# A change to a kernel

A Trainium2 kernel in Tile for eight cores. Each change is traced through the code before it is run; then its result is given, and at the end why.

## The inputs

From the reference program:

~~~python
D_MODEL = 2048
BATCH = 1
SEQ = 256
DEPTH = 1
CHUNK = 64
M_WIDTH = D_MODEL // 2
R_WIDTH = D_MODEL - M_WIDTH
M_HEADS = 4
M_HEAD_DIM = M_WIDTH // M_HEADS
R_BLOCKS = 8
R_BLOCK_DIM = R_WIDTH // R_BLOCKS
CONV_WIDTH = 4
LRU_C = 8.0
N_GROUPS = 4
EXPERTS_PER_GROUP = 8
N_EXPERTS = N_GROUPS * EXPERTS_PER_GROUP
TOP_K = 2
D_EXPERT = D_MODEL // 4
MOE_BLOCK = 128
EPS = 1e-6
IN_SPLITS = [M_WIDTH, M_WIDTH, M_WIDTH, M_WIDTH, M_HEADS, M_HEADS, R_WIDTH, R_WIDTH]
IN_WIDTH = sum(IN_SPLITS)
kernel_name = 'hybrid_mlstm_rglru_hmoe_block'
_first_inputs = setup_float32
_narrow_inputs = setup_float32
~~~

The reference program's inputs, by name, type and shape, before any split over the cores:

~~~text
x: bfloat16 [1, 256, 2048]
c: bfloat16 [1, 2048]
w_ada: bfloat16 [1, 2048, 12288]
b_ada: bfloat16 [1, 12288]
w_in: bfloat16 [1, 2048, 6152]
b_gates: bfloat16 [1, 8]
conv_qk: bfloat16 [1, 4, 2048]
mh_norm_g: bfloat16 [1, 1024]
lru_conv_w: bfloat16 [1, 4, 1024]
lru_conv_b: bfloat16 [1, 1024]
w_lru_a: bfloat16 [1, 8, 128, 128]
b_lru_a: bfloat16 [1, 1024]
w_lru_x: bfloat16 [1, 8, 128, 128]
b_lru_x: bfloat16 [1, 1024]
lru_lambda: bfloat16 [1, 1024]
lru_norm_g: bfloat16 [1, 1024]
w_out: bfloat16 [1, 2048, 2048]
w_group: bfloat16 [1, 2048, 4]
b_group: bfloat16 [1, 4]
w_router: bfloat16 [1, 2048, 32]
b_router: bfloat16 [1, 32]
w_e_gate: bfloat16 [1, 32, 2048, 512]
w_e_up: bfloat16 [1, 32, 2048, 512]
w_e_down: bfloat16 [1, 32, 512, 2048]
final_g: bfloat16 [2048]
~~~

## The kernel

This version passes the check below. Parts that the changes do not touch are left out, as marked.

~~~python
import numpy as np
from contextlib import ExitStack
from concourse import bass, mybir
BF = mybir.dt.bfloat16
F32 = mybir.dt.float32
I32 = mybir.dt.int32
OP = mybir.AluOpType
AF = mybir.ActivationFunctionType
AX = mybir.AxisListType
A4 = ("core_a", "core_b")
A8 = ("core_a", "core_b", "hbm")
ALL = [list(range(8))]
EPS = 1e-6
LN64 = 4.1588830833596715
def input_shard_spec():
    return {
        "mh_norm_g": (None, A4),
        "lru_conv_w": (None, None, A4),
        "lru_conv_b": (None, A4),
        "b_lru_a": (None, A4),
        "b_lru_x": (None, A4),
        "lru_lambda": (None, A4),
# ... lines 23 to 30 left out
def kernel(tc, ins, outs):
    nc = tc.nc
    V, S, G, T, Y = nc.vector, nc.scalar, nc.gpsimd, nc.tensor, nc.sync
    NU = 5
    NF = 12
    tab = np.zeros((8, 192), np.float32)
    for r in range(8):
# ... lines 38 to 45 left out
        tab[r, 180:185] = [1, -12.5, 12.5, 1, 1]
    sel_tab = nc.inline_tensor(tab)
    with tc.sbuf_pool(name="cst", bufs=1) as cst, tc.sbuf_pool(name="wring", bufs=11) as wring, \
            tc.sbuf_pool(name="big", bufs=3) as big, tc.sbuf_pool(name="sm", bufs=2) as sm, \
            tc.psum_pool(name="pa", bufs=4) as pa, tc.psum_pool(name="pb", bufs=4) as pb:
        def bank(pool=pb):
            return pool.tile([128, 512], F32, name="bank")
        def wtile():
            return wring.tile([128, 4096], BF, name="w")
        def bigt(dt=BF):
            return big.tile([128, 4096], BF, name="bigt")
        cT = cst.tile([128, 16], BF, name="cT")
        Y.dma_start(out=cT[:], in_=ins["c"][0].rearrange("(p a) -> p a", a=16))
        x_sb = big.tile([128, 2, 2048], BF, name="bigt")
        xv = ins["x"][0].rearrange("(t p) c -> p t c", p=128)
        Y.dma_start(out=x_sb[:, 0], in_=xv[:, 0])
        Y.dma_start(out=x_sb[:, 1], in_=xv[:, 1])
        pid = nc.partition_id()
        h4 = pid // 2
        par = pid % 2
        ag1 = cst.tile([128, 8, 4], F32, name="ag1")
        agh = cst.tile([128, 8, 42], F32, name="agh")
        yall = cst.tile([128, 8, 2, 256], BF, name="yall")
        x1all = cst.tile([128, 8, 2, 256], BF, name="x1all")
        lgall = cst.tile([128, 8, 2, 37], F32, name="lgall")
        rs = yall
        fin = x1all
        fss = cst.tile([128, 8, 2], F32, name="fss")
        stream = []
        def dep(inst, other, sync=False):
            tc.add_manual_dep(inst.ins, other.ins.name, mybir.DependencyInfo(mybir.DependencyClass.Sync if sync else mybir.DependencyClass.NoSync, mybir.DependencyReason.DATA), reason="order")
        def bulk1(out, in_, free=False, **kw):
            if free:
                Y.dma_start(out=out, in_=in_, **kw)
                return
            d = Y.dma_start(out=out, in_=in_, **kw)
            if len(stream) >= 4:
                dep(d, stream[-4], True)
            stream.append(d)
        def bulk(out, in_, split, n=4, **kw):
            for q in range(n):
                if split == 1 and out.shape[1] == 2 and n == 4:
                    o, i = out[:, q // 2, (q % 2) * 1024:(q % 2 + 1) * 1024], in_[:, q // 2, (q % 2) * 1024:(q % 2 + 1) * 1024]
                else:
                    w = out.shape[1] // n
                    o, i = out[:, q * w:(q + 1) * w], in_[:, q * w:(q + 1) * w]
                bulk1(o, i, **kw)
        def table(name, after):
            p = S.preload_act_table_set(name)
            if after is not None:
                dep(p, after)
            return p
        brow2 = cst.tile([2, 256], BF, name="brow2")
        prow = cst.tile([14, 256], BF, name="prow")
        cq = ins["conv_qk"][0].rearrange("j (g c) -> j g c", g=2)
        Y.dma_start(out=prow[0:4, :], in_=cq[:, 0, bass.ds(h4 * 256, 256)])
        idf = cst.tile([128, 128], F32, name="idf")
        G.memset(idf[:], 0.0)
        G.affine_select(out=idf[:], in_=idf[:], compare_op=OP.not_equal, fill=1.0, base=0, pattern=[[-1, 128]], channel_multiplier=1)
        brow = cst.tile([6, 256], BF, name="brow")
        G.dma_start(out=brow[:], in_=ins["b_ada"][0].rearrange("(s r c) -> s r c", s=6, r=8)[:, bass.ds(pid, 1), :].rearrange("s r c -> s (r c)"))
        G.dma_start(out=brow2[:], in_=ins["b_ada"][0].rearrange("(s h r c) -> s h r c", s=6, h=4, r=2)[5, bass.ds(h4, 1)].rearrange("h r c -> (h r) c"))
        G.dma_start(out=prow[4:8, :], in_=cq[:, 1, bass.ds(h4 * 256, 256)])
        for i, n in enumerate(["mh_norm_g", "lru_conv_b", "b_lru_a", "b_lru_x", "lru_lambda", "lru_norm_g"]):
            G.dma_start(out=prow[8 + i:9 + i, :], in_=ins[n][:])
        G.dma_start(out=prow[0:4, :], in_=ins["lru_conv_w"][0], cond=par > 0)
        wav = ins["w_ada"][0].rearrange("(p a) (s r c) -> p a s r c", p=128, s=6, r=8)
        wada = {}
        def load_ada(s):
            t = wtile()
            v = t[:].rearrange("p (a c) -> p a c", c=256)
            bulk(v, wav[:, :, s, bass.ds(pid, 1), :].rearrange("p a r c -> p a (r c)"), 8)
            wada[s] = v
        load_ada(1)
        load_ada(0)
        wr = cst.tile([128, 2, 36], BF, name="wr")
        bg = cst.tile([1, 8], BF, name="bg")
        brt = cst.tile([1, 36], BF, name="brt")
        fgr = cst.tile([1, 256], BF, name="fgr")
        G.dma_start(out=fgr[:], in_=ins["final_g"][:].unsqueeze(0))
        wlr = cst.tile([128, 2, 2, 128], BF, name="wlr")
        oh = cst.tile([128, 192], F32, name="oh")
        xsh = cst.tile([128, 2, 256], BF, name="xsh")
        wiv = ins["w_in"][0].rearrange("(a p) c -> p a c", p=128)
        c0 = par * 4104
        def load_in(c, cond=None, n=4):
            t = wtile()
            v = t[:].rearrange("p (a c) -> p a c", c=256)
            kw = dict(n=n) if cond is None else dict(cond=cond, n=n, free=True)
            bulk(v, wiv[:, :, bass.ds(c, 256)], 8, **kw)
            return v
        evn = par < 1
        wA = load_in(h4 * 256 + c0)
        wB = load_in(h4 * 256 + c0 + 1024)
        wg = cst.tile([128, 16, 8], BF, name="wg")
        Y.dma_start(out=wg[:], in_=wiv[:, :, 4096:4104])
        G.dma_start(out=oh[:], in_=sel_tab[bass.ds(pid, 1), :].rearrange("o c -> (o c)").partition_broadcast(128))
        G.dma_start(out=bg[:], in_=ins["b_gates"][:])
        Y.dma_start(out=wlr[:, 0], in_=ins["w_lru_a"][0].rearrange("n c d -> c n d"), cond=par > 0)
        Y.dma_start(out=wlr[:, 1], in_=ins["w_lru_x"][0].rearrange("n c d -> c n d"), cond=par > 0)
        wC = load_in(h4 * 256 + 2048, evn, 1)
        wD = load_in(h4 * 256 + 3072, evn, 1)
        G.dma_start(out=wr[:, :, 0:4], in_=ins["w_group"][0].rearrange("(i p) c -> p i c", p=128))
        G.dma_start(out=wr[:, :, 4:36], in_=ins["w_router"][0].rearrange("(i p) c -> p i c", p=128))
        G.dma_start(out=brt[:, 0:4], in_=ins["b_group"][:])
        G.dma_start(out=brt[:, 4:36], in_=ins["b_router"][:])
        load_ada(3)
        for q, w in enumerate((wC, wD)):
            bulk(w, wav[:, :, 5, bass.ds(h4 * 2 + q, 1), :].rearrange("p a r c -> p a (r c)"), 8, n=1, free=True, cond=par > 0)
        load_ada(4)
        load_ada(2)
        wo_t = wtile()
        wo = wo_t[:].rearrange("p (a c) -> p a c", c=256)
        bulk(wo, ins["w_out"][0].rearrange("(a p) c -> p a c", p=128), 8)
        def load_whole(e, cond=None):
            kw = {} if cond is None else dict(cond=cond)
            tl = []
            for k, n_ in enumerate(("w_e_gate", "w_e_up", "w_e_down")):
                src = ins[n_][0][bass.ds(e, 1)].rearrange("r a b -> (r a) b").rearrange("(a p) f -> p a f", p=128)
                n = 8 if k < 2 else 2
                for q in range(2):
                    t = wtile()
                    v = t[:].rearrange("p (a f) -> p a f", a=n)
                    bulk(v, src[:, q * n:(q + 1) * n, :], n // 2, **kw)
                    tl.append(v)
            return tl
        def load_half(e, cond=None, pieces=4):
            kw = dict(n=pieces) if cond is None else dict(cond=cond, n=pieces)
            tl = []
            for k, n_ in enumerate(("w_e_gate", "w_e_up", "w_e_down")):
                src = ins[n_][0][bass.ds(e, 1)].rearrange("r a b -> (r a) b")
                t = wtile()
                if k < 2:
                    v = t[:].rearrange("p (a f) -> p a f", f=256)
                    bulk(v, src.rearrange("(a p) f -> p a f", p=128)[:, :, bass.ds(par * 256, 256)], 8, **kw)
                else:
                    v = t[:].rearrange("p (a f) -> p a f", f=2048)
                    bulk(v, src.rearrange("(h a p) f -> p h a f", p=128, a=2)[:, bass.ds(par, 1)].rearrange("p h a f -> p (h a) f"), 1, **kw)
                tl.append(v)
            return tl
        wex0 = load_whole(pid)
        wex1 = load_half(h4 + 8)
        idb = cst.tile([128, 128], BF, name="idb")
        V.tensor_copy(idb[:], idf[:])
        onef = cst.tile([128, 128], F32, name="onef")
        V.memset(onef[:], 1.0)
        zrow = cst.tile([1, 128], BF, name="zrow")
        V.memset(zrow[:], 0.0)
        oneb = cst.tile([128, 256], BF, name="oneb")
        V.memset(oneb[:], 1.0)
        e6 = cst.tile([6, 6, 2], BF, name="e6")
        V.memset(e6[:], 0.0)
        V.tensor_copy(e6[:, :, 0], idf[0:6, 0:6])
        upf = cst.tile([128, 128], F32, name="upf")
        G.affine_select(out=upf[:], in_=onef[:], compare_op=OP.is_ge, fill=0.0, base=0, pattern=[[1, 128]], channel_multiplier=-1)
        G.tensor_copy(xsh[:], x_sb[:, :, bass.ds(pid * 256, 256)])
        sub = cst.tile([128, 128], BF, name="sub")
        G.affine_select(out=sub[:], in_=oneb[:, 0:128], compare_op=OP.is_gt, fill=0.0, base=0, pattern=[[1, 128]], channel_multiplier=-1)
        neg = cst.tile([128, 128], F32, name="neg")
        V.tensor_scalar(neg[:], upf[:], -1e30, 1e30, OP.mult, OP.add)
        iot = cst.tile([128, 256], BF, name="iot")
        G.iota(iot[:], pattern=[[1, 256]], base=1, channel_multiplier=0, allow_small_or_imprecise_dtypes=True)
        epst = cst.tile([128, 3], F32, name="epst")
# ... lines 209 to 212 left out
        def rsq(out, ssum, scale, tb=None):
            i = S.activation(out, ssum, AF.Ln, bias=eps, scale=scale)
            if tb is not None:
                dep(i, tb)
            return S.activation(out, out, AF.Exp, scale=-0.5)
        with tc.collective(replica_groups=ALL, sems=11, shared_outs=[ag1[:], agh[:], yall[:], x1all[:], lgall[:], fss[:]]) as cc:
            ct = sm.tile([128, 16], F32, name="ct")
# ... lines 220 to 223 left out
            cs = sm.tile([128, 16], F32, name="cs")
            V.tensor_tensor(cs[:], ct[:], cT[:], OP.mult)
            chl = cst.tile([128, 16, 2], BF, name="chl")
            V.tensor_copy(chl[:, :, 0], cs[:])
            V.tensor_tensor(chl[:, :, 1], cs[:], chl[:, :, 0], OP.subtract)
            mod = cst.tile([128, 6, 2], F32, name="mod")
            def adaln(segs, after=None):
                p = bank()
                pv = p[:, 0:24].rearrange("p (s i k) -> p s i k", s=6, i=2)
                for s in segs:
                    for i in range(2):
                        m = T.matmul(pv[:, s, i, :], brow[:, i * 128:(i + 1) * 128], e6[:, s, :], start=True, stop=False)
                        if after is not None:
                            dep(m, after)
                        for a in range(16):
                            after_ = T.matmul(pv[:, s, i, :], wada[s][:, a, i * 128:(i + 1) * 128], chl[:, a, :], start=False, stop=(a == 15))
                lo, hi = min(segs), max(segs) + 1
                V.tensor_reduce(mod[:, lo:hi, :].rearrange("p s i -> p (s i)"), pv[:, lo:hi].rearrange("p s i k -> p (s i) k"), AX.X, OP.add)
                return after_
            ss = cst.tile([128, 3], F32, name="ss")
            rst = cst.tile([128, 2], F32, name="rst")
            sq = big.tile([128, 2, 2048], BF, name="bigt")
# ... lines 246 to 254 left out
            xT = xT_t[:].rearrange("p (a c) -> p a c", c=256)
            lastT = adaln([1])
            for g in range(4):
                pt = bank(pa)
                pv = pt[:].bitcast(BF).rearrange("p (a t c) -> p a t c", a=4, t=2)
                for k in range(4):
                    for t in range(2):
                        i = T.transpose(pv[:, k, t, :], xn[:, t, (4 * g + k) * 128:(4 * g + k + 1) * 128], idb[:])
                        if lastT is not None:
                            dep(i, lastT)
                        lastT = i
                if g % 2 == 0:
                    V.tensor_copy(xT_t[:, g * 1024:(g + 1) * 1024], pt[:].bitcast(BF))
                elif g == 1:
                    S.copy(xT_t[:, g * 1024:(g + 1) * 1024], pt[:].bitcast(BF))
                else:
                    V.tensor_copy(xT_t[:, 3072:3584], pt[:].bitcast(BF)[:, 0:512])
                    S.copy(xT_t[:, 3584:4096], pt[:].bitcast(BF)[:, 512:1024])
                if g == 1:
                    lastT = adaln([0], lastT)
            my1 = cst.tile([128, 4], F32, name="my1")
            V.tensor_scalar(my1[:, 0:2], mod[:, 1, :], 1.0, None, OP.add)
            V.tensor_copy(my1[:, 2:4], mod[:, 0, :])
            inc = cc.remote_dma_broadcast_einops(ag1[:], my1[:], remote_sem=cc.sems[0], repeat="R p f -> S p R f")
            mxs = ExitStack()
            mx = mxs.enter_context(tc.sbuf_pool(name="mx", bufs=1, reuse_waits="tile"))
            pc = cst.tile([128, 2, 14], F32, name="pc")
            ptp = bank()
            for i in range(2):
                lastP = T.transpose(ptp[:].bitcast(BF)[:, i * 14:(i + 1) * 14], prow[:, i * 128:(i + 1) * 128], idb[0:14, 0:14])
                dep(lastP, lastT)
                lastT = lastP
            V.tensor_copy(pc[:].rearrange("p i c -> p (i c)"), ptp[:].bitcast(BF)[:, 0:28])
            warm = bank()
            for _ in range(9):
                i = T.matmul(warm[:, 0:256], idb[:], xT[:, 0], start=True, stop=True)
                dep(i, lastT)
                lastT = i
            dg = mx.tile([128, 2, 2, 4, 128], BF, name="dg")
            for k in range(2):
# ... lines 295 to 297 left out
            rawA = mx.tile([128, 2, 259], BF, name="rawA")
            rawB = mx.tile([128, 2, 259], BF, name="rawB")
# ... lines 300 to 310 left out
            ls = cst.tile([128, 2], F32, name="ls")
            lab = sm.tile([128, 2], F32, name="lab")
            lamf = V.scalar_tensor_tensor(lab[:], pc[:, :, 12], -1.0, pc[:, :, 12], OP.mult, OP.max)
            S.activation(lab[:], lab[:], AF.Exp, scale=-1.0)
            lastlam = S.activation(lab[:], lab[:], AF.Ln, bias=onef[:, 0:1])
            V.scalar_tensor_tensor(ls[:], pc[:, :, 12], 0.0, lab[:], OP.min, OP.subtract)
            V.tensor_scalar(ls[:], ls[:], 4.0, None, OP.mult)
            dep(lamf, lasth)
            def inproj(w, raw, after, mid=None):
                ps = [bank(pa), bank(pa)]
                for a in range(16):
                    for i in range(2):
                        m = T.matmul(ps[i][:, 0:256], w[:, a, i * 128:(i + 1) * 128], hnT[:, a], start=(a == 0), stop=(a == 15))
                        if after is not None:
                            dep(m, after)
                            after = None
                    if a == 9 and mid is not None:
                        after = mid(m)
                V.tensor_copy(raw[:, 0, 3:259], ps[0][:, 0:256])
                S.copy(raw[:, 1, 3:259], ps[1][:, 0:256])
                return m
            def conv(k, raw, p, after=None):
                for i in range(2):
                    for j in range(4):
                        m = T.matmul(p[:, i * 256:(i + 1) * 256], dg[:, k, i, j, :], raw[:, i, j:j + 256], start=(j == 0), stop=(j == 3))
                        if after is not None:
                            dep(m, after)
                            after = None
                return m
            m = inproj(wA, rawA, lastT)
            gp = bank()
            for t in range(2):
                dep(T.matmul(gp[:, t * 8:t * 8 + 8], oneb[0:1, 0:128], bg[0:1, :], start=True, stop=False), m)
                for a in range(16):
                    m = T.matmul(gp[:, t * 8:t * 8 + 8], hnT[:, a, t * 128:(t + 1) * 128], wg[:, a, :], start=False, stop=(a == 15))
            cvA = bank()
            m = conv(0, rawA, cvA, m)
            ysend = cst.tile([128, 2, 256], BF, name="ysend")
            payh = cst.tile([128, 42], F32, name="payh")
            G.memset(payh[:], 0.0)
            gm = mx.tile([128, 2, 2, 4], F32, name="gm")
            V.tensor_tensor(gm[:].rearrange("p t k c -> p (t k) c"), gp[:, 0:16].rearrange("p (t c) -> p t c", c=4),
                            oh[:, 32:36].unsqueeze(1).broadcast_to([128, 4, 4]), OP.mult)
            gif = mx.tile([128, 2, 2], F32, name="gif")
            V.tensor_reduce(gif[:].rearrange("p t k -> p (t k)"), gm[:].rearrange("p t k c -> p (t k) c"), AX.X, OP.add)
            ig, fg = gif[:, :, 0], gif[:, :, 1]
            lf = mx.tile([128, 2], F32, name="lf")
            ab = mx.tile([128, 2], F32, name="ab")
            V.scalar_tensor_tensor(ab[:], fg, -1.0, fg, OP.mult, OP.max)
            S.activation(ab[:], ab[:], AF.Exp, scale=-1.0)
            tb = table("exp_and_others", S.activation(ab[:], ab[:], AF.Ln, bias=onef[:, 0:1]))
            dep(tb, lastlam)
            tbu = tb
            V.scalar_tensor_tensor(lf[:], fg, 0.0, ab[:], OP.min, OP.subtract)
            lfb = mx.tile([128, 2, 128], F32, name="lfb")
            for t in range(2):
                V.tensor_scalar(lfb[:, t], onef[:], lf[:, t:t + 1], None, OP.mult)
            fp = bank()
            def cums(after):
                dep(T.matmul(fp[:, 0:1], upf[:], lf[:, 0:1], start=True, stop=True), after)
                T.matmul(fp[:, 1:2], onef[:], lf[:, 0:1], start=True, stop=False)
                T.matmul(fp[:, 1:2], upf[:], lf[:, 1:2], start=False, stop=True)
                T.matmul(fp[:, 256:384], lfb[:, 0], upf[:], start=True, stop=True)
                T.matmul(fp[:, 384:512], lfb[:, 0], onef[:], start=True, stop=False)
                return T.matmul(fp[:, 384:512], lfb[:, 1], upf[:], start=False, stop=True)
            m = inproj(wB, rawB, m, cums)
            xr = mx.tile([128, 2, 256], F32, name="xr")
            xrb = mx.tile([128, 2, 256], BF, name="xrb")
# ... lines 379 to 381 left out
            ac = mx.tile([128, 2], F32, name="ac")
            V.tensor_tensor(ac[:], ig, fp[:, 0:2], OP.subtract)
            acb = mx.tile([128, 2], F32, name="acb")
            V.tensor_scalar(acb[:], ac[:], -LN64, None, OP.add)
            dgA = mx.tile([128, 2, 128], F32, name="dgA")
            for t in range(2):
                V.tensor_scalar(dgA[:, t], idf[:], ac[:, t:t + 1], None, OP.mult)
            wrf = cst.tile([128, 2, 36], F32, name="wrf")
            G.tensor_copy(wrf[:], wr[:])
            b8 = cst.tile([1, 36], F32, name="b8")
            G.tensor_scalar(b8[:], brt[:], 0.125, None, OP.mult)
            with tc.If(evn) as cnd:
# ... lines 394 to 396 left out
                zer = mx.tile([128, 256], F32, name="zer")
                V.memset(zer[:], 0.0)
                M = mx.tile([128, 256], F32, name="M")
                V.tensor_tensor_scan(M[:], ap[:, 0:256], zer[:], 0.0, OP.max, OP.max)
                X = mx.tile([128, 3, 128], F32, name="X")
# ... lines 402 to 404 left out
                E = mx.tile([128, 3, 128], F32, name="E")
                dep(S.activation(E[:, 0:2], X[:, 0:2], AF.Exp, bias=acb[:, 0:1], scale=-1.0), tb)
                S.activation(E[:, 2], X[:, 2], AF.Exp, bias=acb[:, 1:2], scale=-1.0)
                emb = mx.tile([128, 256], F32, name="emb")
# ... lines 409 to 413 left out
                for k, p in enumerate((cvA, cvB)):
                    th = mx.tile([128, 512], F32, name=f"th{k}")
                    lastk = S.activation(th[:], p[:], AF.Tanh, scale=0.5)
                    dep(lastk, tb)
                    qt = mx.tile([128, 2, 256], BF, name=f"qk{k}")
# ... lines 419 to 421 left out
                va = mx.tile([128, 2, 256], BF, name="va")
# ... lines 423 to 436 left out
                P = mx.tile([128, 3, 128], BF, name="P")
                V.tensor_tensor(P[:].rearrange("p a c -> p (a c)"), sp[:, 0:384], E[:].rearrange("p a c -> p (a c)"), OP.mult)
                og = mx.tile([128, 2, 256], F32, name="og")
                gh = mx.tile([128, 2], F32, name="gh")
                V.tensor_scalar(gh[:], pc[:, :, 8], 0.5, None, OP.mult)
                def oproj(i, lo, hi, p, after):
                    for a in range(lo, hi):
                        m = T.matmul(p[:, 0:256], wD[:, a, i * 128:(i + 1) * 128], hnT[:, a], start=(a == 0), stop=(a == 15))
                        if after is not None:
                            dep(m, after)
                            after = None
                    return m
# ... lines 449 to 454 left out
                den = mx.tile([128, 256], F32, name="den")
                d2 = mx.tile([128, 256], BF, name="d2")
# ... lines 457 to 462 left out
                nsq = mx.tile([128, 2, 256], BF, name="nsq")
# ... lines 464 to 477 left out
                ng = mx.tile([128, 2, 256], F32, name="nog")
# ... lines 479 to 491 left out
            with cnd.Else():
                hb = mx.tile([128, 2, 2], F32, name="hb")
# ... lines 494 to 496 left out
                for k in range(2):
                    p = bank()
                    tt = mx.tile([128, 2, 256], F32, name=f"tg{k}")
                    for i in range(2):
# ... lines 501 to 503 left out
                        prev = ii
                    tg.append(tt)
                p = bank()
                pv = p[:, 0:8].rearrange("p (q i k) -> p q i k", q=2, i=2)
                for q, w in enumerate((wC, wD)):
                    for i in range(2):
                        T.matmul(pv[:, q, i, :], brow2[:, i * 128:(i + 1) * 128], e6[0:2, q, :], start=True, stop=False)
                        for a in range(16):
                            T.matmul(pv[:, q, i, :], w[:, a, i * 128:(i + 1) * 128], chl[:, a, :], start=False, stop=(a == 15))
                V.tensor_reduce(payh[:, 38:42], pv.rearrange("p q i k -> p (q i) k"), AX.X, OP.add)
                la = tg[0]
                aa = mx.tile([128, 2, 256], F32, name="og")
                for i in range(2):
                    V.tensor_scalar(la[:, i], la[:, i], 1.0, ls[:, i:i + 1], OP.add, OP.mult)
                gr = rawB[:, :, 3:259]
                ge = mx.tile([128, 2, 256], F32, name="th0")
                gq = mx.tile([128, 2, 256], F32, name="th1")
                V.scalar_tensor_tensor(gq[:], gr, 0.044715, gr, OP.mult, OP.mult)
                V.scalar_tensor_tensor(gq[:], gq[:], 1.0, gr, OP.add, OP.mult)
                tl_ = mx.tile([128, 2, 256], F32, name="tl")
# ... lines 524 to 540 left out
                ysq = mx.tile([128, 2, 256], BF, name="nsq")
                sp = bank()
                rr = mx.tile([128, 2, 256], F32, name="nog")
                for i in range(2):
# ... lines 545 to 551 left out
                    V.scalar_tensor_tensor(ysend[:, i], yr[:, i], pc[:, i, 13:14], rr[:, i], OP.mult, OP.mult)
            mxs.close()
            lts = ExitStack()
            lt = lts.enter_context(tc.sbuf_pool(name="lt", bufs=2, reuse_waits="tile"))
            inc = cc.remote_dma_broadcast_einops(yall[:], ysend[:], remote_sem=cc.sems[1], repeat="R p i c -> S p R i c")
            lastT = adaln([3])
            shb = lt.tile([128, 2, 128], F32, name="shb2", bufs=1)
            for i in range(2):
                V.tensor_scalar(shb[:, i], onef[:], mod[:, 3, i:i + 1], None, OP.mult)
            V.tensor_copy(payh[:, 0:2], mod[:, 3, :])
            lastT = adaln([4], lastT)
            p = bank()
            dep(T.matmul(p[:, 0:36], onef[0:1, :], b8[:], start=True, stop=False), lastT)
            for i in range(2):
                lastT = T.matmul(p[:, 0:36], shb[:, i], wrf[:, i, :], start=False, stop=(i == 1))
            S.copy(payh[:, 2:38], p[:, 0:36])
            inch = cc.remote_dma_broadcast_einops(agh[:], payh[:], remote_sem=cc.sems[2], repeat="R p f -> S p R f")
            sc2 = cst.tile([128, 2], F32, name="sc2")
            V.tensor_scalar(sc2[:], mod[:, 4, :], 1.0, None, OP.add)
            wsc = cst.tile([128, 2, 36], F32, name="wsc")
            for i in range(2):
                V.tensor_scalar(wsc[:, i], wrf[:, i], sc2[:, i:i + 1], None, OP.mult)
            lastT = adaln([2], lastT)
            xshT = cst.tile([128, 2, 256], F32, name="xshT")
            pxt = bank()
            for i in range(2):
                for t in range(2):
                    m = T.transpose(pxt[:].bitcast(BF)[:, i * 256 + t * 128:i * 256 + (t + 1) * 128], xsh[:, t, i * 128:(i + 1) * 128], idb[:])
                    dep(m, lastT)
                    lastT = m
            V.tensor_copy(xshT[:].rearrange("p i c -> p (i c)"), pxt[:].bitcast(BF)[:, 0:512])
            warm = bank()
            for _ in range(7):
                m = T.matmul(warm[:], idb[:], hnT[:, 0:2].rearrange("p a c -> p (a c)"), start=True, stop=True)
                dep(m, lastT)
                lastT = m
            cc.wait_inc(cc.sems[1], inc, acquire=[yall[:]])
            x1T = cst.tile([128, 2, 256], F32, name="x1T")
            x1b = cst.tile([128, 2, 256], BF, name="x1b")
            sqT = lt.tile([128, 2, 256], F32, name="sqT", bufs=1)
            xsT = lt.tile([128, 2, 256], BF, name="xsT", bufs=1)
            pay = cst.tile([128, 2, 37], F32, name="pay")
            for i in range(2):
                p = bank()
                for k in range(16):
                    r, q = k // 2, k % 2
                    a = r + q if r % 2 == 0 else 8 + (r - 1) + q
                    m = T.matmul(p[:, 0:256], wo[:, a, i * 128:(i + 1) * 128], yall[:, r, q, :], start=(k == 0), stop=(k == 15))
                    if i == 0 and k == 0:
                        dep(m, lastT)
                V.scalar_tensor_tensor(x1T[:, i], p[:, 0:256], mod[:, 2, i:i + 1], xshT[:, i], OP.mult, OP.add)
                lsq = S.activation(sqT[:, i], x1T[:, i], AF.Square)
                V.tensor_scalar(xsT[:, i], x1T[:, i], sc2[:, i:i + 1], None, OP.mult)
            p3 = [bank(pa), bank(pa)]
            for i in range(2):
                for t in range(2):
                    m_ = T.matmul(p3[i][:, t * 37:t * 37 + 36], x1T[:, i, t * 128:(t + 1) * 128], wsc[:, i, :], start=True, stop=True)
                    if i == 0 and t == 0:
                        dep(m_, m)
                for t in range(2):
                    m = T.matmul(p3[i][:, t * 37 + 36:t * 37 + 37], sqT[:, i, t * 128:(t + 1) * 128], onef[:, 0:1], start=True, stop=True)
                if i == 0:
                    V.tensor_copy(pay[:].rearrange("p t c -> p (t c)"), p3[0][:, 0:74])
            V.tensor_tensor(pay[:].rearrange("p t c -> p (t c)"), p3[1][:, 0:74], pay[:].rearrange("p t c -> p (t c)"), OP.add)
            incl = cc.remote_dma_broadcast_einops(lgall[:], pay[:], remote_sem=cc.sems[4], repeat="R p t c -> S p R t c")
            p2 = bank()
            for t in range(2):
                for i in range(2):
                    m_ = T.transpose(p2[:].bitcast(BF)[:, t * 256 + i * 128:t * 256 + (i + 1) * 128], xsT[:, i, t * 128:(t + 1) * 128], idb[:])
                    dep(m_, m)
                    m = m_
            tbr = table("natural_log_exp_and_others", lsq)
            S.copy(x1b[:].rearrange("p t c -> p (t c)"), p2[:].bitcast(BF)[:, 0:512])
            inc = cc.remote_dma_broadcast_einops(x1all[:], x1b[:], remote_sem=cc.sems[3], repeat="R p t c -> S p R t c")
            cc.wait_inc(cc.sems[2], inch, acquire=[agh[:]])
            x1 = lt.tile([128, 2, 256], F32, name="x1", bufs=1)
            gfb = lt.tile([128, 512], F32, name="gfb", bufs=1)
            g2b, fgb = gfb[:, 0:256], gfb[:, 256:512]
            g2c = cst.tile([128, 2], F32, name="g2c")
            G.tensor_copy(g2c[:], agh[:, bass.ds(h4 * 2 + 1, 1), bass.ds(par * 2 + 38, 2)].rearrange("p o c -> p (o c)"))
            p = bank(pa)
            for t in range(2):
                for i in range(2):
                    m_ = T.transpose(p[:, (t * 2 + i) * 128:(t * 2 + i + 1) * 128], x1T[:, i, t * 128:(t + 1) * 128], idf[:])
                    dep(m_, m)
                    m = m_
            S.copy(x1[:].rearrange("p t c -> p (t c)"), p[:])
            dgt = lt.tile([128, 2, 128], F32, name="dgt", bufs=1)
            for i in range(2):
                G.tensor_scalar(dgt[:, i], idf[:], g2c[:, i:i + 1], None, OP.mult)
            warm = bank()
            for _ in range(9):
                m_ = T.matmul(warm[:], idb[:], hnT[:, 0:2].rearrange("p a c -> p (a c)"), start=True, stop=True)
                dep(m_, m)
                m = m_
            P8 = [bank(pa) for _ in range(4)] + [bank() for _ in range(4)]
            rot = [0]
            def nxt():
                rot[0] += 1
                return P8[5 + rot[0] % 3]
            lb = lt.tile([128, 36], F32, name="lb", bufs=1)
            V.tensor_reduce(lb[:], agh[:, :, 2:38].rearrange("p r c -> p c r"), AX.X, OP.add)
            cc.wait_inc(cc.sems[4], incl, acquire=[lgall[:]])
            lg = lt.tile([128, 2, 37], F32, name="lg", bufs=1)
            V.tensor_reduce(lg[:].rearrange("p t c -> p (t c)"), lgall[:].rearrange("p r t c -> p (t c) r"), AX.X, OP.add)
            r2 = cst.tile([128, 2], F32, name="r2")
            rsq(r2[:], lg[:, :, 36], 1.0 / 2048, tbr)
            L = lt.tile([128, 2, 36], F32, name="L", bufs=1)
            lgb = lt.tile([128, 2], BF, name="lgb", bufs=1)
# ... lines 661 to 664 left out
            for t in range(2):
                V.scalar_tensor_tensor(L[:, t], lg[:, t, 0:36], r2[:, t:t + 1], lb[:], OP.mult, OP.add)
            gx = lt.tile([128, 2], F32, name="gx", bufs=1)
            V.tensor_reduce(gx[:], L[:, :, 0:4], AX.X, OP.max)
            ge = lt.tile([128, 2, 4], F32, name="gexp", bufs=1)
            V.tensor_tensor(ge[:], L[:, :, 0:4], gx[:].unsqueeze(2).broadcast_to([128, 2, 4]), OP.subtract)
            pen = lt.tile([128, 2, 4], F32, name="pen", bufs=1)
            V.tensor_scalar(pen[:], ge[:], 0.0, -1e30, OP.is_lt, OP.mult)
            S.activation(ge[:], ge[:], AF.Exp)
            Lm = lt.tile([128, 2, 4, 8], F32, name="Lm", bufs=1)
            for t in range(2):
                V.tensor_tensor(Lm[:, t], L[:, t, 4:36].rearrange("p (g e) -> p g e", g=4), pen[:, t].unsqueeze(2).broadcast_to([128, 4, 8]), OP.add)
            m8 = lt.tile([128, 2, 8], F32, name="m8", bufs=1)
            for t in range(2):
                V.max(m8[:, t], Lm[:, t].rearrange("p g e -> p (g e)"))
            sel = lt.tile([128, 2, 32], F32, name="sel", bufs=1)
            selb = lt.tile([128, 2, 32], BF, name="selb", bufs=1)
# ... lines 682 to 698 left out
            psel = lt.tile([128, 2, 32], F32, name="psel", bufs=1)
            V.scalar_tensor_tensor(psel[:].rearrange("p t e -> p (t e)"), pp[:, 0:64], 1.0, sel[:].rearrange("p t e -> p (t e)"), OP.add, OP.mult)
            ps_ = lt.tile([128, 2, 6], F32, name="ps_", bufs=1)
            ws = lt.tile([128, 2, 6], F32, name="ws", bufs=1)
            t8 = lt.tile([128, 2, 8], F32, name="t8", bufs=1)
# ... lines 704 to 706 left out
            Sel = lt.tile([128, 6, 2, 128], BF, name="Sel", bufs=1)
            Wsl = lt.tile([128, 6, 2, 128], BF, name="Wsl", bufs=1)
            def select(j, after=None):
                for t in range(2):
                    i = V.tensor_scalar(Sel[:, j, t], iot[:, 0:128], ps_[:, t, j:j + 1], r2[:, t:t + 1], OP.is_equal, OP.mult)
                    if after is not None:
                        dep(i, after)
                return i
            lsel = select(0)
            t32 = lt.tile([128, 2, 32], F32, name="t32", bufs=1)
            oh32 = oh[:, 140:172].unsqueeze(1).broadcast_to([128, 2, 32])
            cnt = lt.tile([128, 32], F32, name="cnt", bufs=1)
            dep(V.tensor_copy(cnt[:], pp[:, 64:96]), lsel)
            fi = lt.tile([1, 16], F32, name="fi", bufs=1)
            tk = lt.tile([1, 2, 32], F32, name="tk", bufs=1)
# ... lines 722 to 727 left out
            ci0 = cst.tile([1, 2], I32, name="ci0")
            lci0 = V.tensor_copy(ci0[:], fi[:, 0:2])
            big_ = lt.tile([128, 32], F32, name="big_", bufs=1)
            i = V.tensor_scalar(big_[:], cnt[:], 128.0, None, OP.is_gt)
            dep(i, lci0)
            ne = lt.tile([128, 32], F32, name="ne", bufs=1)
            V.scalar_tensor_tensor(ne[:], cnt[:], 0.0, oh[:, 76:108], OP.is_gt, OP.mult)
            V.tensor_tensor(ne[:], ne[:], big_[:], OP.add)
            cum = lt.tile([128, 32], F32, name="cum", bufs=1)
            V.tensor_tensor_scan(cum[:], onef[:, 0:32], ne[:], 0.0, OP.mult, OP.add)
            beg = lt.tile([128, 32], F32, name="beg", bufs=1)
            V.tensor_tensor(beg[:], cum[:], ne[:], OP.subtract)
            qq = lt.tile([128, NU], F32, name="qq", bufs=1)
# ... lines 741 to 743 left out
            def perU(a, p=128):
                return a.unsqueeze(1).broadcast_to([p, NU, 32])
            U = lt.tile([128, NU, 32], F32, name="U", bufs=1)
            kk = lt.tile([128, NU, 32], F32, name="kk", bufs=1)
# ... lines 748 to 751 left out
            U = lt.tile([128, 4, 32], F32, name="U4", bufs=1)
# ... lines 753 to 755 left out
            ci = cst.tile([1, 16], I32, name="ci")
            ti = lt.tile([1, 4, 32], F32, name="ti", bufs=1)
            V.tensor_tensor(ti[:], U[0:1, 0:4], oh[0:1, 44:76].unsqueeze(1).broadcast_to([1, 4, 32]), OP.mult)
            V.tensor_reduce(fi[:, 8:12], ti[:], AX.X, OP.add)
            V.tensor_reduce(fi[:, 12:13], U[0:1, 1], AX.X, OP.add)
            V.tensor_reduce(fi[:, 13:14], U[0:1, 2:4].rearrange("p u e -> p (u e)"), AX.X, OP.add)
            lci = V.tensor_copy(ci[:, 8:16], fi[:, 8:16])
            i = V.tensor_scalar(kk[:], kk[:], 1.0, 128.0, OP.subtract, OP.mult)
            dep(i, lci)
            V.tensor_tensor(kk[:], kk[:], perU(oh[:, 108:140]), OP.add)
            off = lt.tile([128, NU], F32, name="off", bufs=1)
            V.tensor_tensor(kk[:], kk[:], Uk[:], OP.mult)
            V.tensor_reduce(off[:], kk[:], AX.X, OP.add)
            V.tensor_tensor(off[:, 2:3], off[:, 2:3], off[:, 3:4], OP.add)
            V.tensor_copy(off[:, 3:4], off[:, 4:5])
            tj = lt.tile([1, 4, 32], F32, name="tj", bufs=1)
            V.tensor_tensor(tj[:], U[0:1, 0:4], cnt[0:1, :].unsqueeze(1).broadcast_to([1, 4, 32]), OP.mult)
            V.tensor_reduce(fi[:, 2:6], tj[:], AX.X, OP.add)
            V.tensor_tensor(fi[:, 2:6], fi[:, 2:6], off[0:1, 0:4], OP.subtract)
            V.tensor_scalar(fi[:, 2:6], fi[:, 2:6], 32.0, 128.0, OP.max, OP.min)
            ci2 = cst.tile([1, 4], I32, name="ci2")
            lci2 = V.tensor_copy(ci2[:], fi[:, 2:6])
            eid = Y.value_load(ci[0:1, 8:9], min_val=0, max_val=31)
            wexu = [load_whole(eid)]
            nwY = Y.value_load(ci[0:1, 12:13], min_val=0, max_val=1)
            eid = Y.value_load(ci[0:1, 9:10], min_val=0, max_val=31)
            wexu.append(load_whole(eid, nwY > 0))
            nhY = Y.value_load(ci[0:1, 13:14], min_val=0, max_val=2)
            wexh = []
            for u in range(2):
                eid = Y.value_load(ci[0:1, 10 + u:11 + u], min_val=0, max_val=31)
                wexh.append(load_half(eid, nhY > u, 2))
            nm = lt.tile([128, 2], F32, name="nm", bufs=1)
            V.tensor_scalar(nm[:], m8[:, :, 0], -1.0, None, OP.mult)
            Pe = lt.tile([128, 2, 32], F32, name="Pe", bufs=1)
            es = lt.tile([128, 2], F32, name="es", bufs=1)
            gs = lt.tile([128, 2], F32, name="gs", bufs=1)
            dep(V.tensor_reduce(gs[:], ge[:], AX.X, OP.add), lsel)
            for t in range(2):
                lastexp = S.activation(Pe[:, t], Lm[:, t].rearrange("p g e -> p (g e)"), AF.Exp, bias=nm[:, t:t + 1])
                i = V.scalar_tensor_tensor(Pe[:, t], sel[:, t], 1.0, Pe[:, t], OP.mult, OP.mult, accum_out=es[:, t:t + 1])
                dep(i, lsel)
            tbs = table("silu_and_others", lastexp)
            S.copy(gfb[:], lg2[:])
            V.tensor_tensor(es[:], es[:], gs[:], OP.mult)
            V.reciprocal(es[:], es[:])
# ... lines 802 to 804 left out
            acc = lt.tile([128, 2, 2048], BF, name="acc", bufs=1)
            snd_t = lt.tile([128, 4096], BF, name="snd", bufs=1)
            yl = lt.tile([128, 2, 2048], BF, name="yl", bufs=1)
            pcl = lt.tile([128, 2, 2, 128], BF, name="pcl", bufs=1)
            regs = {}
            def shape_of(j):
                src = ci0[0:1, j:j + 1] if j < 2 else ci2[0:1, j - 2:j - 1]
                cv = T.value_load(src, min_val=32, max_val=128)
                rg = T.shape_register(3 + j % 2)
                regs[j] = (rg, T.move_shape([rg], [[(1, cv)]]))
            def dmm(j, o, l, rr_, **kw):
                if j < 0:
                    return T.matmul(o, l, rr_, **kw)
                rg, mv = regs[j]
                m = T.matmul(o.shape_from_register(rg), l, rr_.shape_from_register(rg), **kw)
                tc.add_manual_dep(m.ins, mv.ins.name, mybir.DependencyInfo(mybir.DependencyClass.NoSync, mybir.DependencyReason.DATA), reason="shape")
                return m
            def evict(o, p, c):
                if c % 2:
                    return V.tensor_copy(o, p[:])
                return S.copy(o, p[:])
# ... lines 826 to 848 left out
            def slotT(j, out, pt):
                for t in range(2):
                    T.transpose(pt[:].bitcast(BF)[:, t * 128:(t + 1) * 128], Wsl[:, j, t, :], idb[:])
                V.tensor_copy(out.rearrange("p t c -> p (t c)"), pt[:].bitcast(BF)[:, 0:256])
            def addacc(c, t):
                p = nxt()
                for b in range(2):
                    T.matmul(p[:], pcl[:, b, t, :], yl[:, b, c * 512:(c + 1) * 512], start=(b == 0), stop=(b == 1))
                evict(acc[:, t, c * 512:(c + 1) * 512], p, t)
            def fold(b, c, t):
                p = nxt()
                o = acc[:, t, c * 512:(c + 1) * 512]
                T.matmul(p[:], pcl[:, b, t, :], yl[:, b, c * 512:(c + 1) * 512], start=True, stop=True)
                V.tensor_tensor(o, o, p[:], OP.add)
            def expert(j, wg_, nh, wd):
# ... lines 864 to 875 left out
                hh = lt.tile([128, 4, 128], BF, name="hh")
# ... lines 877 to 879 left out
                for k in range(2):
# ... lines 881 to 887 left out
                    if k == 0:
                        si = lt.tile([128, 512], F32, name="si", bufs=1)
# ... lines 890 to 926 left out
            def wsel(j):
                for t in range(2):
                    V.tensor_scalar(Wsl[:, j, t], iot[:, 0:128], ps_[:, t, j:j + 1], ws[:, t, j:j + 1], OP.is_equal, OP.mult)
# ... lines 930 to 932 left out
            def late(last):
                for t in range(2):
                    tm = lt.tile([128, 4, 32], F32, name="tm", bufs=2)
                    i = V.tensor_tensor(tm[:], U[:], psel[:, t].unsqueeze(1).broadcast_to([128, 4, 32]), OP.mult)
                    dep(i, lci2)
                    dep(i, last)
                    V.tensor_reduce(ps_[:, t, 2:6], tm[:], AX.X, OP.add)
                    V.tensor_tensor(ps_[:, t, 2:6], ps_[:, t, 2:6], off[:, 0:4], OP.subtract)
                for t in range(2):
                    tw = lt.tile([128, 4, 32], F32, name="tm", bufs=2)
                    V.tensor_tensor(tw[:], U[:], Pe[:, t].unsqueeze(1).broadcast_to([128, 4, 32]), OP.mult)
                    V.tensor_reduce(ws[:, t, 2:6], tw[:], AX.X, OP.add)
# ... lines 945 to 948 left out
            def whole(u):
                wu = wexu[u]
                if u:
                    shape_of(u + 2)
                expert(u + 2, lambda k, a: wu[2 * k + a // 8][:, a % 8], 4, lambda ht: wu[4 + ht // 2][:, ht % 2])
            def half(u):
                wu = wexh[u]
                shape_of(u + 4)
                expert(u + 4, lambda k, a: wu[k][:, a], 2, lambda ht: wu[2][:, ht])
# ... lines 958 to 987 left out
            zb = cst.tile([128, 2, 256], BF, name="zb")
            zs = cst.tile([128, 2], F32, name="zs")
            ob = big.tile([128, 2, 2048], BF, name="bigt")
            ov = outs[0][0].rearrange("(t p) c -> p t c", p=128)
            incs = []
            for t in range(2):
# ... lines 994 to 997 left out
                z = lt.tile([128, 256], F32, name="z")
                V.tensor_tensor(z[:], p[:, 0:256], g2b, OP.mult)
                V.tensor_tensor(z[:], z[:], x1[:, t], OP.add)
                dmp = lt.tile([128, 256], BF, name="dmp", bufs=1)
# ... lines 1002 to 1010 left out
            for t in range(2):
                inc, inc2 = incs[t]
                cc.wait_inc(cc.sems[9 + t], inc2, acquire=[fss[:, :, t:t + 1]])
                fs = lt.tile([128, 1], F32, name="fs")
                V.tensor_reduce(fs[:], fss[:, :, t], AX.X, OP.add)
                fr = lt.tile([128, 1], F32, name="fr")
# ... lines 1017 to 1026 left out
~~~

## The check

Each version is built for the chip and then run in the instruction-level simulator with its race detector on. The run must end, and the outputs must be finite and agree with the reference within bounds. A version can fail by a data race, a semaphore race, a deadlock, NaN or inf, wrong values, a read of memory that it has not written, or a refusal by the build. The simulator fills memory that was never written with NaN and refuses most reads of bytes that still belong to an earlier tile. Tile gives a tile its slot at its first write; tiles of one tag take their slots in the order in which the code first writes them, while other ready work may be reordered; a deadlock over slots is found when the kernel is built.

## Change 1, to the kernel above

~~~diff
--- before.py
+++ after.py
@@ -55,7 +55,7 @@
         def bigt(dt=BF):
             return big.tile([128, 4096], BF, name="bigt")
         cT = cst.tile([128, 16], BF, name="cT")
-        Y.dma_start(out=cT[:], in_=ins["c"][0].rearrange("(p a) -> p a", a=16))
+        S.dma_start(out=cT[:], in_=ins["c"][0].rearrange("(p a) -> p a", a=16))
         x_sb = big.tile([128, 2, 2048], BF, name="bigt")
         xv = ins["x"][0].rearrange("(t p) c -> p t c", p=128)
         Y.dma_start(out=x_sb[:, 0], in_=xv[:, 0])
@@ -64,7 +64,7 @@
         h4 = pid // 2
         par = pid % 2
         ag1 = cst.tile([128, 8, 4], F32, name="ag1")
-        agh = cst.tile([128, 8, 42], F32, name="agh")
+        agh = cst.tile([128, 8, 7], F32, name="agh")
         yall = cst.tile([128, 8, 2, 256], BF, name="yall")
         x1all = cst.tile([128, 8, 2, 256], BF, name="x1all")
         lgall = cst.tile([128, 8, 2, 37], F32, name="lgall")
@@ -139,7 +139,8 @@
         wB = load_in(h4 * 256 + c0 + 1024)
         wg = cst.tile([128, 16, 8], BF, name="wg")
         Y.dma_start(out=wg[:], in_=wiv[:, :, 4096:4104])
-        G.dma_start(out=oh[:], in_=sel_tab[bass.ds(pid, 1), :].rearrange("o c -> (o c)").partition_broadcast(128))
+        ohr = cst.tile([1, 192], F32, name="ohr")
+        G.dma_start(out=ohr[:], in_=sel_tab[bass.ds(pid, 1), :])
         G.dma_start(out=bg[:], in_=ins["b_gates"][:])
         Y.dma_start(out=wlr[:, 0], in_=ins["w_lru_a"][0].rearrange("n c d -> c n d"), cond=par > 0)
         Y.dma_start(out=wlr[:, 1], in_=ins["w_lru_x"][0].rearrange("n c d -> c n d"), cond=par > 0)
@@ -157,7 +158,7 @@
         wo_t = wtile()
         wo = wo_t[:].rearrange("p (a c) -> p a c", c=256)
         bulk(wo, ins["w_out"][0].rearrange("(a p) c -> p a c", p=128), 8)
-        def load_whole(e, cond=None):
+        def load_whole(e, cond=None, mid=None):
             kw = {} if cond is None else dict(cond=cond)
             tl = []
             for k, n_ in enumerate(("w_e_gate", "w_e_up", "w_e_down")):
@@ -168,6 +169,8 @@
                     v = t[:].rearrange("p (a f) -> p a f", a=n)
                     bulk(v, src[:, q * n:(q + 1) * n, :], n // 2, **kw)
                     tl.append(v)
+                if k == 0 and mid is not None:
+                    mid()
             return tl
         def load_half(e, cond=None, pieces=4):
             kw = dict(n=pieces) if cond is None else dict(cond=cond, n=pieces)
@@ -346,7 +349,7 @@
             cvA = bank()
             m = conv(0, rawA, cvA, m)
             ysend = cst.tile([128, 2, 256], BF, name="ysend")
-            payh = cst.tile([128, 42], F32, name="payh")
+            payh = cst.tile([128, 7], F32, name="payh")
             G.memset(payh[:], 0.0)
             gm = mx.tile([128, 2, 2, 4], F32, name="gm")
             V.tensor_tensor(gm[:].rearrange("p t k c -> p (t k) c"), gp[:, 0:16].rearrange("p (t c) -> p t c", c=4),
@@ -510,7 +513,7 @@
                         T.matmul(pv[:, q, i, :], brow2[:, i * 128:(i + 1) * 128], e6[0:2, q, :], start=True, stop=False)
                         for a in range(16):
                             T.matmul(pv[:, q, i, :], w[:, a, i * 128:(i + 1) * 128], chl[:, a, :], start=False, stop=(a == 15))
-                V.tensor_reduce(payh[:, 38:42], pv.rearrange("p q i k -> p (q i) k"), AX.X, OP.add)
+                V.tensor_reduce(payh[:, 3:7], pv.rearrange("p q i k -> p (q i) k"), AX.X, OP.add)
                 la = tg[0]
                 aa = mx.tile([128, 2, 256], F32, name="og")
                 for i in range(2):
@@ -555,17 +558,19 @@
             lt = lts.enter_context(tc.sbuf_pool(name="lt", bufs=2, reuse_waits="tile"))
             inc = cc.remote_dma_broadcast_einops(yall[:], ysend[:], remote_sem=cc.sems[1], repeat="R p i c -> S p R i c")
             lastT = adaln([3])
-            shb = lt.tile([128, 2, 128], F32, name="shb2", bufs=1)
-            for i in range(2):
-                V.tensor_scalar(shb[:, i], onef[:], mod[:, 3, i:i + 1], None, OP.mult)
             V.tensor_copy(payh[:, 0:2], mod[:, 3, :])
             lastT = adaln([4], lastT)
             p = bank()
-            dep(T.matmul(p[:, 0:36], onef[0:1, :], b8[:], start=True, stop=False), lastT)
+            dep(T.matmul(p[0:36, 0:1], b8[:], onef[0:1, 0:1], start=True, stop=False), lastT)
             for i in range(2):
-                lastT = T.matmul(p[:, 0:36], shb[:, i], wrf[:, i, :], start=False, stop=(i == 1))
-            S.copy(payh[:, 2:38], p[:, 0:36])
+                lastT = T.matmul(p[0:36, 0:1], wrf[:, i, :], mod[:, 3, i:i + 1], start=False, stop=(i == 1))
+            S.copy(payh[0:36, 2:3], p[0:36, 0:1])
             inch = cc.remote_dma_broadcast_einops(agh[:], payh[:], remote_sem=cc.sems[2], repeat="R p f -> S p R f")
+            p = bank()
+            m = T.matmul(p[:, 0:192], onef[0:1, :], ohr[:], start=True, stop=True)
+            dep(m, lastT)
+            lastT = m
+            S.copy(oh[:], p[:, 0:192])
             sc2 = cst.tile([128, 2], F32, name="sc2")
             V.tensor_scalar(sc2[:], mod[:, 4, :], 1.0, None, OP.add)
             wsc = cst.tile([128, 2, 36], F32, name="wsc")
@@ -628,7 +633,7 @@
             gfb = lt.tile([128, 512], F32, name="gfb", bufs=1)
             g2b, fgb = gfb[:, 0:256], gfb[:, 256:512]
             g2c = cst.tile([128, 2], F32, name="g2c")
-            G.tensor_copy(g2c[:], agh[:, bass.ds(h4 * 2 + 1, 1), bass.ds(par * 2 + 38, 2)].rearrange("p o c -> p (o c)"))
+            G.tensor_copy(g2c[:], agh[:, bass.ds(h4 * 2 + 1, 1), bass.ds(par * 2 + 3, 2)].rearrange("p o c -> p (o c)"))
             p = bank(pa)
             for t in range(2):
                 for i in range(2):
@@ -639,6 +644,16 @@
             dgt = lt.tile([128, 2, 128], F32, name="dgt", bufs=1)
             for i in range(2):
                 G.tensor_scalar(dgt[:, i], idf[:], g2c[:, i:i + 1], None, OP.mult)
+            lbc = lt.tile([36, 1], F32, name="lbc", bufs=1)
+            V.tensor_reduce(lbc[:], agh[0:36, :, 2:3].rearrange("p r c -> p c r"), AX.X, OP.add)
+            lbb = lt.tile([36, 128], F32, name="lbb", bufs=1)
+            V.tensor_scalar(lbb[:], onef[0:36, :], lbc[:], None, OP.mult)
+            p = bank(pa)
+            m_ = T.matmul(p[:, 0:36], lbb[:], idf[0:36, 0:36], start=True, stop=True)
+            dep(m_, m)
+            m = m_
+            lb = lt.tile([128, 36], F32, name="lb", bufs=1)
+            S.copy(lb[:], p[:, 0:36])
             warm = bank()
             for _ in range(9):
                 m_ = T.matmul(warm[:], idb[:], hnT[:, 0:2].rearrange("p a c -> p (a c)"), start=True, stop=True)
@@ -649,8 +664,6 @@
             def nxt():
                 rot[0] += 1
                 return P8[5 + rot[0] % 3]
-            lb = lt.tile([128, 36], F32, name="lb", bufs=1)
-            V.tensor_reduce(lb[:], agh[:, :, 2:38].rearrange("p r c -> p c r"), AX.X, OP.add)
             cc.wait_inc(cc.sems[4], incl, acquire=[lgall[:]])
             lg = lt.tile([128, 2, 37], F32, name="lg", bufs=1)
             V.tensor_reduce(lg[:].rearrange("p t c -> p (t c)"), lgall[:].rearrange("p r t c -> p (t c) r"), AX.X, OP.add)
@@ -776,10 +789,12 @@
             ci2 = cst.tile([1, 4], I32, name="ci2")
             lci2 = V.tensor_copy(ci2[:], fi[:, 2:6])
             eid = Y.value_load(ci[0:1, 8:9], min_val=0, max_val=31)
-            wexu = [load_whole(eid)]
-            nwY = Y.value_load(ci[0:1, 12:13], min_val=0, max_val=1)
-            eid = Y.value_load(ci[0:1, 9:10], min_val=0, max_val=31)
-            wexu.append(load_whole(eid, nwY > 0))
+            later = []
+            def more():
+                later.append(Y.value_load(ci[0:1, 12:13], min_val=0, max_val=1))
+                later.append(Y.value_load(ci[0:1, 9:10], min_val=0, max_val=31))
+            wexu = [load_whole(eid, mid=more)]
+            wexu.append(load_whole(later[1], later[0] > 0))
             nhY = Y.value_load(ci[0:1, 13:14], min_val=0, max_val=2)
             wexh = []
             for u in range(2):
~~~

### Trace

1. The hunks in order.
 - `cT` load: the issuing queue moves from `Y` to `S`.
 - `agh` shrinks from [128,8,42] to [128,8,7].
 - The DMA that broadcast `sel_tab` into `oh` [128,192] is replaced by a one-row load into the new `ohr` [1,192] in `cst`.
 - `load_whole` gains `mid`, called after k == 0.
 - `payh` shrinks to [128,7]; the odd-core reduce moves to columns 3:7.
 - `shb2` goes. The router-bias matmul writes `p[0:36, 0:1]`; `payh[0:36, 2:3]` takes it.
 - A new `pb` bank holds `onef[0:1, :]` times `ohr`, and `S.copy(oh[:], p[:, 0:192])` fills `oh`.
 - `g2c` reads at `par * 2 + 3`.
 - New `lbc`, `lbb` and one `pa` bank build `lb`; the old reduce into `lb` goes.
 - Two `Y.value_load`s move into `more`.

2. `cT` on `S`. The Trainium skill's DMA page says that ACT-issued DMAs are hardware-generated plain copies on the same 16 engines as SP's. The copy is plain bf16 to bf16. The consumer `V.tensor_tensor(cs[:], ct[:], cT[:], OP.mult)` gets its wait from the tile dependency. Nothing is lost here.

3. `agh` and `payh` shapes. The broadcast `repeat="R p f -> S p R f"` takes [128,7] into [128,8,7], and f agrees. Column use: 0:2 holds `mod[:, 3, :]`, 2:3 the bias column, 3:7 the odd core's four values. `g2c` starts at 3 for par = 0 and 5 for par = 1, width 2, so it ends at 5 or 7, inside 7. Its row `h4 * 2 + 1` is an odd core, which is the one whose Else branch writes 3:7. Rows 36 to 127 of column 2 and, on even cores, columns 3:7 come from `G.memset(payh[:], 0.0)`. Every byte sent is written.

4. Router bias arithmetic. Is the transposed form the same sum? With lhsT = `b8[:]` [1,36] and rhs `onef[0:1, 0:1]`, the output is [36,1] = b8. Then lhsT = `wrf[:, i, :]` [128,36] and rhs `mod[:, 3, i:i + 1]` [128,1] add the sum over p of wrf times the shift, for i = 0 and 1. All are F32, start on the first, stop at i = 1. The old form multiplied a broadcast shift by the same weights, so each of 128 rows held this vector. Receiving side: `lbc` sums column 2 over r = 0..7 on 36 partitions; b8 carries the 0.125, so eight cores give one full bias. `lbb[k, m]` = lbc[k]; `lbb.T @ idf[0:36, 0:36]` gives out[m, n] = lbc[n], which is [128,36]. `S.copy(lb[:], p[:, 0:36])` reads PSUM on ScalarE into SBUF, F32. Values agree.

5. Order of the `agh` read. `cc.wait_inc(cc.sems[2], inch, acquire=[agh[:]])` stands ahead of both `g2c` and `lbc`. The new read lies after it, as the old reduce did. The semaphore count is untouched, since there is still one broadcast on `sems[2]`.

6. PSUM banks. `pa` has four slots: `p3` takes two, the x1 transpose one, and the new `lb` bank the fourth. Then `P8` asks for four more, each needing earlier readers to finish: `pay` copy and add, `S.copy(x1...)`, `S.copy(lb...)`. None of these readers depends on a `P8` bank, so no cycle follows. The extra `pb` bank for `oh` is released by its own `S.copy`.

7. `mid=more`. `load_whole(eid, mid=more)` issues gate loads (q = 0, 1), then calls `more` once at k == 0, filling `later[0]` with nwY and `later[1]` with eid. `load_whole(later[1], later[0] > 0)` then receives (eid, cond) in the same meaning as before. Both source words, `ci[0:1, 12:13]` and `ci[0:1, 9:10]`, were written by `lci`. The first call's `e` is bound as an argument, so the later value cannot replace it. This closes.

8. `ohr` operands. `ohr` [1,192] F32 loads row pid of the table. The matmul has lhsT `onef[0:1, :]` [1,128], rhs [1,192], output [128,192]: 768 bytes, within one 2 KiB bank. Multiplying by 1.0 broadcasts the row. Legal.

9. Who reads `oh`, and when? The only writer is now `S.copy(oh[:], p[:, 0:192])`, issued after `inch`, past the `mxs.close()` that follows the If/Else. Readers printed: `oh[:, 76:108]` for `ne`, `oh[:, 108:140]` for `kk`, `oh[:, 140:172]` for `oh32`, `oh[0:1, 44:76]` for `ti`: all in the routing part, after the write. One more remains, in the gate section right after `cvA`:
 `V.tensor_tensor(gm[:]..., gp[:, 0:16]..., oh[:, 32:36].unsqueeze(1).broadcast_to([128, 4, 4]), OP.mult)`.

10. Does anything write `oh[:, 32:36]` before that line? In the old code it was `G.dma_start(out=oh[:], in_=sel_tab[...]...partition_broadcast(128))`, standing beside the `wg` load. The diff removes it and writes only `ohr` there. No hunk touches the `gm` line, and `oh = cst.tile([128, 192], F32, name="oh")` is only a declaration. Printed lines between declaration and `gm` contain no other store to `oh`. Some stretches there are left out, but the passing code's whole-tile load needed no second writer.

11. Could the scheduler move the late copy ahead of `gm`? The dependencies follow code order: the read in `gm` comes first, so the later copy is a write after read and must wait for it. Moreover the copy's matmul carries `dep(m, lastT)` behind the bias matmuls, which follow the mLSTM branch in code. The order is fixed: read, then first write. At the read the tile has had no first write, hence no contents and not even a slot.

12. What the read yields. `gm` lies outside `tc.If(evn)`, so all eight cores execute it. The operand would be bytes nobody wrote: NaN fill, spreading into `gif`, `lf` and `ac`, or a refusal by whichever tool notices a tile read before its first write. The failing act is the read itself, ahead of any output value.

13. Weighing. The arithmetic, bank use, sizes and the moved loads hold. One fault is certain on every schedule: `gm` multiplies by `oh[:, 32:36]` before `S.copy(oh[:], ...)`, its only remaining writer. A NaN symptom or a stuck slot are possible guises, but the earliest event is a read of never-written memory. The forecast is failure by G.

Verdict before the run: it reads memory that it has not written, or goes out of bounds (chance of passing: 3 in 100).

### Result

The version read memory that it had not written, or went out of bounds.

~~~text
concourse.bass_interp.WorkerFailure: Worker process crashed during simulation: 1 (exit code 1), 2 (exit code 1), 3 (exit code 1), 4 (exit code 1), 5 (exit code 1), 7 (exit code 1), 8 (exit code 1)
Worker 1 raised RuntimeError: Attempt to read data for sbuf tensor oh_166 (id: 25) accessed memory that's uninitialized
(The other workers' errors are in this exception's `raised`, and on stderr.)
~~~

## Trying a fix

Steps 9 to 12 found this fault: the named tensor `oh_166` is `oh`, read by the `gm` multiply at `oh[:, 32:36]` before its only write. The message's list gives seven worker exits, and the quoted RuntimeError is worker 1's. The one-row load can stay if the broadcast precedes `gm`.

~~~diff
--- before.py
+++ after.py
@@ -289,4 +289,9 @@
                 lastT = lastP
             V.tensor_copy(pc[:].rearrange("p i c -> p (i c)"), ptp[:].bitcast(BF)[:, 0:28])
+            poh = bank()
+            lastP = T.matmul(poh[:, 0:192], onef[0:1, :], ohr[:], start=True, stop=True)
+            dep(lastP, lastT)
+            lastT = lastP
+            S.copy(oh[:], poh[:, 0:192])
             warm = bank()
             for _ in range(9):
@@ -567,9 +572,4 @@
             S.copy(payh[0:36, 2:3], p[0:36, 0:1])
             inch = cc.remote_dma_broadcast_einops(agh[:], payh[:], remote_sem=cc.sems[2], repeat="R p f -> S p R f")
-            p = bank()
-            m = T.matmul(p[:, 0:192], onef[0:1, :], ohr[:], start=True, stop=True)
-            dep(m, lastT)
-            lastT = m
-            S.copy(oh[:], p[:, 0:192])
             sc2 = cst.tile([128, 2], F32, name="sc2")
             V.tensor_scalar(sc2[:], mod[:, 4, :], 1.0, None, OP.add)
~~~

The row's matmul and `S.copy` now stand ahead of `gm` and every printed reader of `oh`, so each reader waits for written data. The short-lived `pb` bank is only moved; its release needs just the row load, the matmul and the copy, so no slot cycle is expected. An even earlier reader in a left-out line, or a second fault in the new bias path that the crash hid, remains possible but unlikely. Chance of passing: 84 in 100.

The patched version passed the check.

The run confirms that with the `ohr` matmul and `S.copy` ahead of `gm` the version passes in the simulator; the patched version was not run on a chip. The patch cures the fault and keeps the one-row load. It gives up the late placement: through `dep`, the `warm` and `inproj` matmuls now queue behind a matmul that waits for `ohr`. The message names neither `gm` nor the columns; those come from the code.

## Why change 1 failed

A read takes its data from a write that stands before it in code order; a write that stands later can only wait for that read. The check's text supplies the verdict: a version can fail by a read of memory that it has not written. Before the change, the whole-tile load of `oh`, standing beside the `wg` load, gave `gm` its producer.

By the code, a chip would be harmed too: `gm` would multiply the gate values by whatever bytes lay there, and `gif`, `lf` and `ac` follow from it (not run).

The trace in hindsight. Steps 9 and 10 decided it, and they hold. Step 10 leaned partly on left-out lines between the declaration and `gm`; the message shows that the bytes of `oh` that were read had no earlier writer, though it does not say which columns these were. Step 12 left open NaN or a refusal; the run gave the refusal. The run does not bear out the last words of step 11, that the tile had not even a slot: the build accepted the read, and the simulator refused it for its missing contents. The patched version keeps the `cT` load on `S`, the new router bias, the smaller `agh` and `payh`, `lbc` and `lbb`, and `more`, and it keeps the `ohr` matmul at an earlier place. So steps 2 to 8, which closed those, are borne out in the simulator only, save the sentence of step 6 on the late `pb` bank for `oh`, which that version does not have.

To carry over. When a change replaces the load of a constant tile by a computed copy placed later in the code, list every reader of that tile and check that each stands after the new writer, above all readers in code the diff does not touch.
